# A change to a kernel

A Trainium2 kernel in Tile. Each change is traced through the code before it is run; then its result is given, and at the end why.

## The inputs

From the reference program:

~~~python
D_MODEL = 1024
BATCH = 1
SEQ = 256
DEPTH = 1
D_MIX = D_MODEL
ATTN_WIDTH = D_MIX // 2
CONV_WIDTH = D_MIX - ATTN_WIDTH
N_HEADS = 8
HEAD_DIM = ATTN_WIDTH // N_HEADS
CONV_KERNEL = 31
MOBA_BLOCK = 256
MOBA_TOPK = 3
Q_CHUNK = 64
ROPE_THETA = 10000.0
D_FF = -(-8 * D_MODEL // (3 * 256)) * 256
EPS = 1e-6
D_IN = 3 * ATTN_WIDTH + 2 * CONV_WIDTH
kernel_name = "hymba_conformer_moba_swiglu"
_drawn_inputs = setup_inputs
def setup_inputs(seed: int = 0) -> dict:
    key = jax.random.key(seed)
    ks = jax.random.split(key, 16)
    f32 = jnp.float32
    L = DEPTH
    def nrm(k, shape, scale):
        return jax.random.normal(k, shape, f32) * scale
    return {
        "x": jax.random.normal(ks[0], (BATCH, SEQ, D_MODEL), f32),
        "norm1_g": 1.0 + nrm(ks[1], (L, D_MODEL), 0.02),
        "w_in": nrm(ks[2], (L, D_MODEL, D_IN), D_MODEL ** -0.5),
        "glu_b": nrm(ks[3], (L, 2 * CONV_WIDTH), 0.02),
        "q_norm_g": 1.0 + nrm(ks[4], (L, HEAD_DIM), 0.02),
        "k_norm_g": 1.0 + nrm(ks[5], (L, HEAD_DIM), 0.02),
        "dw_w": nrm(ks[6], (L, CONV_KERNEL, CONV_WIDTH), CONV_KERNEL ** -0.5),
        "dw_b": nrm(ks[7], (L, CONV_WIDTH), 0.02),
        "conv_ln_g": 1.0 + nrm(ks[8], (L, CONV_WIDTH), 0.02),
        "conv_ln_b": nrm(ks[9], (L, CONV_WIDTH), 0.02),
        "w_out": nrm(ks[10], (L, D_MIX, D_MODEL), D_MIX ** -0.5),
        "norm2_g": 1.0 + nrm(ks[11], (L, D_MODEL), 0.02),
        "w_gate": nrm(ks[12], (L, D_MODEL, D_FF), D_MODEL ** -0.5),
        "w_up": nrm(ks[13], (L, D_MODEL, D_FF), D_MODEL ** -0.5),
        "w_down": nrm(ks[14], (L, D_FF, D_MODEL), D_FF ** -0.5),
    }
def setup_inputs(seed=0):
    import zlib
    import numpy as np
    out = dict(_drawn_inputs(seed))
    spreads = {}
    factors = {'norm1_g': 4.977,
     'glu_b': 6.43,
     'q_norm_g': 8.0,
     'k_norm_g': 8.0,
     'dw_b': 9.299,
     'conv_ln_g': 19.186,
     'conv_ln_b': 19.161,
     'norm2_g': 4.096}
    for name, (base, spread) in spreads.items():
        noise = np.random.default_rng([zlib.crc32(name.encode()), seed]).standard_normal(out[name].shape)
        drawn = base * np.exp(spread * noise) if base else spread * noise
        out[name] = __import__('jax').numpy.asarray(drawn.astype(out[name].dtype))
    for name, factor in factors.items():
        out[name] = (out[name] * factor).astype(out[name].dtype)
    return out
~~~

## The kernel

This version passes the check below.

~~~python
from contextlib import ExitStack
import numpy as np
import concourse.bass as bass
import concourse.tile as tile
from concourse import mybir
F32 = mybir.dt.float32
F32R = mybir.dt.float32r
I32 = mybir.dt.int32
BF16 = mybir.dt.bfloat16
AF = mybir.ActivationFunctionType
ALU = mybir.AluOpType
AX = mybir.AxisListType
P = 128
D = 1024
T = 256
NT = T // P
KT = D // P
W = 512
H = 8
HD = 64
FF = 2816
NF = FF // P
TAPS = 31
EPS = 1e-6
NB = 47
BW = 2048
PIECE = 1024
WRAP = 60
R3 = 2 * WRAP + 1
COLS = 2 * P + 2 * WRAP
WARM = 18
RAW = 4
WGT = 7
LEAD = 4
HEAD_EXP = 1
HF_WAIT = 3
LN_WAIT = 2
NORM_WAIT = 3
CG_STEP = 6
SQ_STEP = 10
SPECTRA = 21
PW_GAP = 3
K_GAP = 2
Q_GAP = 2
QT_WAIT = 2
KT_WAIT = 3
S_WAIT = 4
GLU0_WAIT = 3
L1 = 8
L2 = 28
W_FIRST = 1
SWAP = 31
SS_WAIT = 4
RES_WAIT = 0
TURN_WAIT = 2
EVICT = 1
LAST = 4
SUMS_WAIT = 6
WIDTHS = (W, W, W, T, W, W)
STARTS = (0, 512, 1024, 1536, 1792, 2304)
SHARED = (1, 4, 5)
HOMES = ("big_h", "big_l", "side")
FIRST_TURN = 3
def _order():
    chunk = lambda c: [("g", c, z, kh, a) for z in range(2) for kh in range(2) for a in range(2)]
    rows = lambda a, b: [("f", f) for f in range(a, b)]
    order = [("g", 0, z, kh, a) for kh in range(2) for z in range(2) for a in range(2)]
    def stage(c, others):
        for j in range(8):
            if j < 7:
                order.append(("s", c, j))
            order.append(others[j])
    stage(1, chunk(2))
    order.extend(("h", 3, 0, kh, a) for kh in range(2) for a in range(2))
    stage(4, rows(0, 8))
    stage(5, rows(8, 16))
    return order + rows(16, NF)
def _plan():
    base = 14
    block = {}
    for c, width in enumerate(WIDTHS):
        for z in range(2 if width == W else 1):
            for kh in range(2):
                block[c, z, kh] = base
                base += 1
    loads, sources, homes = list(range(2, 14)), [], {}
    for i in range(14):
        sources += [(i, 0, None, ()), (i, 1, None, (("load",),))]
    quarters = [[block[c, z, kh] for z in range(2) for kh in range(2)] for c in SHARED]
    for n, (b11, b21, b12, b22) in enumerate(quarters):
        for j, b in enumerate((b11, b12, b22)):
            homes[b] = HOMES[(n + j) % 3]
    for kind, *unit in _order():
        if kind != "s":
            i, a = (base + unit[0] // 2, unit[0] % 2) if kind == "f" else (block[tuple(unit[:3])], unit[3])
            if a == 0:
                loads.append(i)
            sources.append((i, a, None, (("load",),) if a else ()))
            continue
        c, j = unit
        n = SHARED.index(c)
        b11, b21, b12, b22 = quarters[n]
        after = (None,) * 4 if n + 1 == len(SHARED) else quarters[n + 1]
        i, add, more, then = ((b11, None, None, None), (b11, b12, (b12, b22), None), (b11, b22, (b11, b21), None),
                              (b21, None, None, "load"), (b12, None, None, after[0]), (b22, None, None, after[2]),
                              (b11, None, None, after[3]))[j]
        if i == b21:
            loads.append(i)
        for a in range(2):
            acts = (("add",) + more,) if more else ()
            if a and then is not None:
                acts += (("load",),) if then == "load" else (("home", then),)
            sources.append((i, a, add, acts))
    return loads, sources, homes, quarters[0]
def _round12(a):
    i = np.ascontiguousarray(a, np.float32).view(np.uint32).astype(np.uint64)
    i = (i + 0x7FF + ((i >> 12) & 1)) & ~np.uint64(0xFFF)
    return i.astype(np.uint32).view(np.float32)
def _parts(a):
    hi = _round12(a)
    return np.stack([hi, a - hi], 1)
def _constants():
    def odd(n, at):
        ang = np.pi * ((np.arange(n // 2)[None, :] * 2 + 1) * np.asarray(at)[:, None] % (2 * n)) / n
        return np.cos(ang), np.sin(ang)
    c, s = odd(T, np.arange(T))
    fwd = _parts(np.concatenate([c, -s], 1).astype(np.float32).reshape(NT, P, T).transpose(1, 0, 2))
    inv = np.zeros((3, P, T))
    inv[0], inv[1] = 2 / T * c.T, -2 / T * s.T
    wrapped = np.arange(TAPS - 1)
    c, s = (2 / WRAP * a.T for a in odd(WRAP, TAPS - 1 + wrapped))
    inv[2, :R3 - 1, :TAPS - 1] = np.concatenate([c, -c, -s, -s], 0)
    inv[2, R3 - 1, :P] = 1
    inv = _parts(inv.astype(np.float32).transpose(1, 0, 2))
    c, s = odd(WRAP, wrapped)
    ends = np.zeros((32, R3 - 1), np.float32)
    ends[32 - len(wrapped):] = np.concatenate([c, -s, c, -s], 1)
    hi = _round12(ends)
    ends = np.concatenate([hi, ends - hi, hi], 0)
    lag = TAPS - 1 - np.arange(TAPS)
    (c, s), (cw, sw) = odd(T, lag), odd(WRAP, lag)
    fw = np.concatenate([c, -s, cw, -sw, -sw, cw], 1).astype(np.float32)
    hi = _round12(fw)
    taps = np.zeros((96, COLS + P), np.float32)
    taps[0:TAPS, :COLS], taps[32:32 + TAPS, :COLS], taps[64:64 + TAPS, :COLS] = hi, hi, fw - hi
    taps[TAPS, COLS:] = taps[32 + TAPS, COLS:] = 1
    out = {"fwd": fwd, "inv": inv, "ends": ends, "taps": taps}
    freq = np.power(np.float32(10000.0), -np.arange(0, HD, 2, dtype=np.float32) / np.float32(HD)).astype(np.float32)
    ang = np.arange(T, dtype=np.float32)[:, None] * freq[None, :]
    cos, sin = np.cos(ang.astype(np.float64)), np.sin(ang.astype(np.float64))
    tab = np.concatenate([cos, cos, -sin, sin], 1).astype(np.float32)
    out["rope"] = np.ascontiguousarray(tab.reshape(NT, P, 2 * HD).transpose(1, 0, 2))
    q, k = np.arange(P)[:, None], np.arange(P)[None, :]
    tri = np.where(k <= q, 0.0, -1e30)
    out["mask"] = np.concatenate([tri, np.zeros((P, P)), tri], 1).astype(np.float32)
    out["ident"] = np.eye(P, dtype=np.float32)
    return out
def keep_order(nc, tc):
    info = lambda: mybir.DependencyInfo(mybir.DependencyClass.NoSync, mybir.DependencyReason.DATA)
    last = {}
    for ins in list(nc.cur_bb.bb.instructions):
        if not hasattr(ins, "engine") or type(ins).__name__.startswith("BassTile"):
            continue
        if ins.engine in last:
            tc.add_manual_dep(ins, last[ins.engine].name, info(), reason="order")
        last[ins.engine] = ins
def build(nc, tc, t):
    with ExitStack() as ctx:
        _build(nc, tc, t, ctx)
    keep_order(nc, tc)
def _build(nc, tc, t, ctx):
    pool = lambda name, bufs=1, **kw: ctx.enter_context(tc.tile_pool(name=name, bufs=bufs, **kw))
    const = pool("const")
    keep = pool("keep")
    raw = pool("raw", RAW)
    wgt = pool("wgt", WGT)
    psum = pool("psum", 1, space=bass.MemoryType.PSUM)
    early_ctx = ExitStack()
    early = early_ctx.enter_context(tc.tile_pool(name="early", bufs=1))
    def mm_bank(name, cols=512):
        return psum.tile([P, cols], F32, name=name, tag="mm", bufs=4)
    def t_bank(name, tag="t"):
        return psum.tile([P, 512], F32, name=name, tag=tag, bufs=2)
    def work(name, tag, bufs, shape=(P, W), dt=F32):
        return early.tile(list(shape), dt, name=name, tag=tag, bufs=bufs)
    def put(pl, name, shape, eng=nc.sync, **kw):
        tl = pl.tile(shape, F32, name="c_" + name, **kw)
        eng.dma_start(tl, t[name])
        return tl
    heads3 = lambda ap: ap.rearrange("p (h d) -> p h d", h=H)
    tasks = []
    now = [0]
    def spawn(gen, wait=0):
        tasks.append([now[0] + wait, gen])
    def step():
        for task in list(tasks):
            while task in tasks and task[0] <= now[0]:
                try:
                    task[0] = now[0] + next(task[1])
                except StopIteration:
                    tasks.remove(task)
        now[0] += 1
    blocks, pieces = {}, []
    loads, sources, homes, first_shared = _plan()
    def load(i):
        if i in homes:
            pl = late_pool[0] if homes[i] == "side" else keep
            r = pl.tile([P, BW], F32, name=f"raw{i}", tag=homes[i])
        else:
            r = raw.tile([P, BW], F32, name=f"raw{i}", tag="raw")
        nc.sync.dma_start(r, t["w"][i - 2])
        blocks[i] = r
    def load_next():
        if loads:
            load(loads.pop(0))
    def split(dst, src, eng):
        nc.scalar.activation(dst[0], src, AF.Copy)
        eng.tensor_tensor(dst[1], src, dst[0].bitcast(F32), op=ALU.subtract)
    def new_piece():
        j = len(pieces)
        pieces.append([wgt.tile([P, PIECE], F32R, name=f"w{s}{j}", tag="w" + s) for s in "hl"])
        return pieces[-1], j
    waiting = []
    late_pool = [None]
    cut = lambda a: slice(a * PIECE, (a + 1) * PIECE)
    def feed(upto):
        while len(pieces) <= min(upto + 1, len(sources) - 1):
            dst, j = new_piece()
            i, a, add, then = sources[j]
            src = blocks[i][:, cut(a)]
            if add is not None:
                nc.vector.tensor_tensor(src, src, blocks[add][:, cut(a)], op=ALU.add)
            nc.scalar.activation(dst[0], src, AF.Copy)
            waiting.append((dst, src, j))
        while waiting and waiting[0][2] <= upto:
            dst, src, j = waiting.pop(0)
            i, a, add, then = sources[j]
            nc.vector.tensor_tensor(dst[1], src, dst[0].bitcast(F32), op=ALU.subtract)
            for what, *args in then:
                if what == "load":
                    load_next()
                elif what == "home":
                    load(args[0])
                else:
                    to, more = args
                    nc.gpsimd.dma_start(blocks[to][:, cut(a)], t["w"][more - 2][:, cut(a)], accum_op=ALU.add)
    def wpart(j, a):
        return [p[:, a * W:(a + 1) * W] for p in pieces[j]]
    def wtile(col, width):
        j, c = divmod(col, PIECE)
        return [p[:, c:c + width] for p in pieces[j]]
    def mm3(out, lhs, rhs, start, stop):
        nc.tensor.matmul(out, lhs[0], rhs[0], start=start, stop=False)
        nc.tensor.matmul(out, lhs[0], rhs[1], start=False, stop=False)
        nc.tensor.matmul(out, lhs[1], rhs[0], start=False, stop=stop)
    def seed(y, v):
        nc.vector.tensor_scalar(y.bitcast(I32), v.bitcast(I32), -0.5, 0x5F3759DF, op0=ALU.mult, op1=ALU.add)
    def newton(y, v, a):
        for _ in range(3):
            nc.gpsimd.tensor_tensor(a, y, y, op=ALU.mult)
            nc.gpsimd.tensor_tensor(a, a, v, op=ALU.mult)
            nc.gpsimd.tensor_scalar(a, a, -0.5, 1.5, op0=ALU.mult, op1=ALU.add)
            nc.gpsimd.tensor_tensor(y, y, a, op=ALU.mult)
    def rsqrt(pl, v, n, name):
        y = pl.tile([P, n], F32, name=name)
        a = pl.tile([P, n], F32, name=name + "a")
        seed(y, v)
        for _ in range(3):
            nc.vector.scalar_tensor_tensor(a, y, -0.5, y, op0=ALU.mult, op1=ALU.mult)
            nc.vector.tensor_tensor(a, a, v, op=ALU.mult)
            nc.vector.scalar_tensor_tensor(y, a, 1.5, y, op0=ALU.add, op1=ALU.mult)
        return y
    zeros = const.tile([P, T], BF16, name="zeros")
    nc.vector.memset(zeros, 0.0)
    one = const.tile([P, 1], F32, name="one")
    nc.vector.memset(one, 1.0)
    table = const.tile([P, 1], F32, name="table")
    g1 = put(const, "g1", [P, KT], nc.scalar)
    nc.scalar.activation(table, one, AF.Sigmoid)
    xT, w0 = [], []
    for j in range(KT // 2):
        r = raw.tile([P, BW], F32, name=f"first{j}", tag="raw")
        for kt in range(2):
            row = r[:, kt * (W + T):(kt + 1) * (W + T)]
            nc.sync.dma_start(row, t["first"][2 * j + kt])
            w0.append(row[:, 0:W])
            xT.append(row[:, W:])
    warm = t_bank("warm")
    for _ in range(WARM):
        nc.tensor.matmul(warm[:, 0:T], zeros[:, 0:P], zeros, start=True, stop=True)
    xh = keep.tile([P, KT, T], F32R, name="xh", tag="big_h")
    xl = keep.tile([P, KT, T], F32R, name="xl", tag="big_l")
    def split_x(kt):
        nc.scalar.activation(xh[:, kt, :], xT[kt], AF.Copy, scale=g1[:, kt:kt + 1])
        yield
        nc.vector.scalar_tensor_tensor(xl[:, kt, :], xT[kt], g1[:, kt:kt + 1], xh[:, kt, :].bitcast(F32),
                                       op0=ALU.mult, op1=ALU.subtract)
        yield
    def split_w(dst, src):
        nc.scalar.activation(dst[0], src, AF.Copy)
        yield
        nc.vector.tensor_tensor(dst[1], src, dst[0].bitcast(F32), op=ALU.subtract)
        yield
    xtok = []
    def load_xtok(i):
        xtok.append(early.tile([P, D], F32, name=f"xtok{i}", tag=("hh", "hl")[i]))
        nc.sync.dma_start(xtok[i], t["xtok"][i])
    for kt in range(KT):
        if kt % 2 == 0:
            dst, _ = new_piece()
        sl = slice(kt % 2 * W, kt % 2 * W + W)
        both = [split_x(kt), split_w([p[:, sl] for p in dst], w0[kt])]
        if kt < W_FIRST:
            both.reverse()
        for _ in range(2):
            for s in both:
                next(s)
        if kt == 1:
            load_next()
            rope = put(early, "rope", [P, NT, 2 * HD])
            gqk = put(early, "gqk", [P, 2, 2 * HD])
        elif kt == 3:
            load_next()
            load_xtok(0)
        elif kt == 5:
            load_xtok(1)
            load_next()
    ident = put(const, "ident", [P, P])
    load_next()
    taps = put(early, "taps", [96, COLS + P], tag="Y", bufs=3)
    dwr = early.tile([96, W], F32, name="dwr", tag="Y", bufs=3)
    nc.sync.dma_start(dwr, t["dw_w"])
    mask = put(early, "mask", [P, 3 * P])
    G = {}
    spans = ((0, P), (P, P), (2 * P, R3 - 1))
    spl = (slice(0, P), slice(P, 3 * P))
    v = early.tile([P, NT + 2 * NT * H], F32, name="v")
    c = early.tile([P, NT + 2 * NT * H], F32, name="c")
    ca = early.tile([P, NT + 2 * NT * H], F32, name="ca")
    v1e = early.tile([P, NT], F32, name="v1e")
    nk = NT * H
    early_part, late_part = slice(0, nk + NT), slice(nk + NT, None)
    by_head = lambda a: {1: a[:, 0:nk].rearrange("p (i h) -> p i h", i=NT),
                         0: a[:, late_part].rearrange("p (i h) -> p i h", i=NT)}
    mq, cqk, rstd1 = by_head(v), by_head(c), c[:, nk:nk + NT]
    sums = early.tile([P, NT, 2], F32, name="sums1")
    cg = early.tile([P, 2, NT, 2 * HD], F32, name="cg")
    def tables_task():
        nc.vector.tensor_tensor(cg, rope[:, None].to_broadcast([P, 2, NT, 2 * HD]),
                                gqk[:, :, None, :].to_broadcast([P, 2, NT, 2 * HD]), op=ALU.mult)
        yield SQ_STEP - CG_STEP
        for i in range(NT):
            for a in range(2):
                sq = work(f"sqx{i}{a}", "sqx", 1)
                nc.scalar.activation(sq, xtok[i][:, a * W:(a + 1) * W], AF.Square, accum_out=sums[:, i, a:a + 1])
        x = v[:, nk:nk + NT]
        nc.gpsimd.tensor_tensor(x, sums[:, :, 0], sums[:, :, 1], op=ALU.add)
        nc.gpsimd.tensor_scalar(x, x, 1.0 / D, EPS, op0=ALU.mult, op1=ALU.add)
        nc.gpsimd.tensor_scalar(v1e, x, EPS, None, op0=ALU.mult)
        yield 2
        G["glub"] = put(early, "glub", [P, 2, W])
        G["cols"] = put(const, "cols", [P, 16])
    def spectra_task():
        tapr = G["tapr"] = early.tile([96, COLS + P], F32R, name="tapr")
        nc.scalar.activation(tapr, taps, AF.Copy)
        dws = G["dws"] = early.tile([96, W], F32R, name="dws")
        nc.scalar.activation(dws, dwr, AF.Copy)
        nc.vector.tensor_tensor(dws[32:64, :], dwr[32:64, :], dws[32:64, :].bitcast(F32), op=ALU.subtract)
        yield PW_GAP
        Ws = G["Ws"] = early.tile([P, 3, W], F32, name="Ws")
        for j, (o, n) in enumerate(spans):
            b = t_bank(f"pw{j}")
            nc.tensor.matmul(b[:n, :], tapr[:, o:o + n], dws, start=True, stop=True)
            nc.scalar.activation(Ws[:n, j, :], b[:n, :], AF.Copy)
            yield 1
    def rope_half(bank, z, i, name):
        hw = HD // 2
        p3 = heads3(bank)
        t1, t2 = (work(f"{name}t{a}{i}", "tmp", 6) for a in "12")
        t23 = heads3(t2)
        tab = lambda a, b: cg[:, z, i, None, a:b].to_broadcast([P, H, b - a])
        nc.vector.tensor_tensor(heads3(t1), p3, tab(0, HD), op=ALU.mult)
        nc.vector.tensor_tensor(t23[:, :, :hw], p3[:, :, hw:], tab(HD, HD + hw), op=ALU.mult)
        nc.vector.tensor_tensor(t23[:, :, hw:], p3[:, :, :hw], tab(HD + hw, 2 * HD), op=ALU.mult)
        sq = work(f"{name}sq{i}", "sq", 2)
        nc.scalar.activation(sq, bank, AF.Square)
        nc.vector.tensor_tensor(t1, t1, t2, op=ALU.add)
        return t1, lambda: nc.vector.tensor_reduce(mq[z][:, i, :], heads3(sq), axis=AX.X, op=ALU.add)
    def root(part):
        seed(c[:, part], v[:, part])
        newton(c[:, part], v[:, part], ca[:, part])
    def mean_square(z):
        for i in range(NT):
            nc.vector.tensor_scalar(mq[z][:, i, :], mq[z][:, i, :], 1.0 / HD, v1e[:, i:i + 1], op0=ALU.mult, op1=ALU.add)
    def k_task(banks):
        kr, totals = [], []
        for i in range(NT):
            t1, total = rope_half(banks[i], 1, i, "k")
            kr.append(t1)
            totals.append(total)
            yield K_GAP
        G["kr"] = kr
        for total in totals:
            total()
        mean_square(1)
        root(early_part)
    def transposed(rs, dst, name):
        for i in range(NT):
            b = t_bank(f"{name}T{i}").rearrange("p (a q) -> p a q", a=4)
            for a in range(4):
                nc.tensor.transpose(b[:, a, :], rs[i][:, a * P:(a + 1) * P], ident)
            nc.scalar.activation(dst[:, :, i * P:(i + 1) * P], b, AF.Copy)
            yield 1
    def first_norm():
        nc.vector.tensor_reduce(v[:, 0:NT], sums, axis=AX.X, op=ALU.add)
        nc.vector.tensor_scalar(v[:, 0:NT], v[:, 0:NT], 1.0 / D, EPS, op0=ALU.mult, op1=ALU.add)
        G["v1e"] = early.tile([P, NT], F32, name="v1e")
        nc.vector.tensor_scalar(G["v1e"], v[:, 0:NT], EPS, None, op0=ALU.mult)
    def q_task(banks):
        kqT = keep.tile([P, 2, 4, T], F32, name="kqT", tag="x2T")
        G["kT"], G["qT"] = kqT[:, 0], kqT[:, 1]
        qr, totals = [], []
        for i in range(NT):
            t1, total = rope_half(banks[i], 0, i, "q")
            totals.append(total)
            qr.append(t1)
            if i == 0:
                yield Q_GAP
        spawn(transposed(qr, G["qT"], "q"), QT_WAIT)
        yield 1
        for i in range(NT):
            r3 = heads3(G["kr"][i])
            nc.vector.tensor_tensor(r3, r3, cqk[1][:, i, :, None].to_broadcast([P, H, HD]), op=ALU.mult)
        spawn(transposed(G["kr"], G["kT"], "k"), KT_WAIT)
        yield 1
        for total in totals:
            total()
        mean_square(0)
        root(late_part)
        G["scq"] = early.tile([P, NT, H], F32, name="scq")
        nc.gpsimd.tensor_scalar(G["scq"], cqk[0], HD ** -0.5, None, op0=ALU.mult)
        for name, shape in (("fwd", [P, 2, NT, T]), ("ends", [96, R3 - 1]), ("inv", [P, 2, 3, T])):
            tl = early.tile(shape, F32R, name=name)
            nc.gpsimd.dma_start(tl, t[name])
            G[name] = tl if name == "ends" else (tl[:, 0], tl[:, 1])
        yield S_WAIT
        G["sums"] = early.tile([P, NT, H], F32, name="sums")
        G["pT"] = [None] * H
        for j in range(H // 2):
            spawn(pair_task(j), 3 * j)
    def pair_task(j):
        banks = [t_bank(f"S{2 * j + a}", "s") for a in range(2)]
        for out, q, k in ((slice(0, P), slice(0, P), slice(0, P)), (slice(P, 3 * P), slice(P, T), slice(0, T))):
            for a in range(2):
                rows = slice(a * HD, (a + 1) * HD)
                nc.tensor.matmul(banks[a][:, out], G["qT"][rows, j, q], G["kT"][rows, j, k], start=True, stop=True)
        for a in range(2):
            spawn(head_task(2 * j + a, banks[a], a), 1)
        yield 0
    def head_task(h, S, odd):
        sm = work(f"sm{h}", "sm", 3, shape=(P, 3 * P))
        mx = work(f"mx{h}", "mx", 4, shape=(P, NT))
        for i in range(NT):
            nc.vector.tensor_tensor_reduce(out=sm[:, spl[i]], in0=S[:, spl[i]], in1=mask[:, spl[i]], op0=ALU.add,
                                           op1=ALU.max, scale=1.0, scalar=-3e38, accum_out=mx[:, i:i + 1])
        bi = work(f"bi{h}", "bi", 4, shape=(P, NT))
        scq = G["scq"]
        nc.vector.scalar_tensor_tensor(bi, mx, -1.0, scq[:, :, h], op0=ALU.mult, op1=ALU.mult)
        yield HEAD_EXP + odd
        p = work(f"p{h}", "p", 3, shape=(P, 3 * P))
        s = G["sums"][:, :, h]
        for i in range(NT):
            nc.scalar.activation(p[:, spl[i]], sm[:, spl[i]], AF.Exp, bias=bi[:, i:i + 1], scale=scq[:, i, h:h + 1],
                                 accum_out=s[:, i:i + 1])
        if h == H - 1:
            nc.scalar.activation(table, one, AF.Silu)
        yield 1
        rec = work(f"rec{h}", "rec", 2, shape=(P, NT))
        nc.vector.reciprocal(rec, s)
        for i in range(NT):
            nc.vector.tensor_scalar(p[:, spl[i]], p[:, spl[i]], rec[:, i:i + 1], 1.0, op0=ALU.mult, op1=ALU.mult)
        yield 2
        b = t_bank(f"pT{h}")
        for a in range(3):
            nc.tensor.transpose(b[:, a * P:(a + 1) * P], p[:, a * P:(a + 1) * P], ident)
        G["pT"][h] = work(f"pTs{h}", f"pTs{h}", 1, shape=(P, 3 * P))
        nc.scalar.activation(G["pT"][h], b[:, 0:3 * P], AF.Copy)
    def gate_task(banks):
        G["sg"] = early.tile([P, NT, W], F32, name="sgt", tag="sg")
        us = []
        for i in range(NT):
            u = work(f"ug{i}", "tmp", 6)
            nc.vector.scalar_tensor_tensor(u, banks[i], rstd1[:, i:i + 1], G["glub"][:, 1, :], op0=ALU.mult, op1=ALU.add)
            us.append(u)
        yield 2
        for i in range(NT):
            nc.scalar.activation(G["sg"][:, i, :], us[i], AF.Sigmoid)
        nc.scalar.activation(table, one, AF.Exp)
    def conv_task(banks):
        hh = early.tile([P, NT, W], F32R, name="hh", tag="hh")
        hl = early.tile([P, NT, W], F32R, name="hl", tag="hl")
        us = []
        for i in range(NT):
            u = work(f"ua{i}", "tmp", 6)
            nc.vector.scalar_tensor_tensor(u, banks[i], rstd1[:, i:i + 1], G["glub"][:, 0, :], op0=ALU.mult, op1=ALU.add)
            nc.vector.tensor_tensor(u, u, G["sg"][:, i, :], op=ALU.mult)
            nc.scalar.activation(hh[:, i, :], u, AF.Copy)
            us.append(u)
            if i:
                nc.vector.tensor_tensor(hl[:, 0, :], us[0], hh[:, 0, :].bitcast(F32), op=ALU.subtract)
            yield 1
        nc.vector.tensor_tensor(hl[:, 1, :], us[1], hh[:, 1, :].bitcast(F32), op=ALU.subtract)
        tail = early.tile([96, W], F32R, name="tail")
        for a, part in enumerate((hh, hh, hl)):
            nc.gpsimd.dma_start(tail[32 * a:32 * a + 32, :], part[96:, 1, :])
        yield HF_WAIT
        fwd = G["fwd"]
        hf = []
        def spectrum(j):
            o, n = spans[j]
            b = t_bank(f"hf{j}", "s")
            for i in range(NT):
                mm3(b[:n, :], [f[:, i, o:o + n] for f in fwd], (hh[:, i, :], hl[:, i, :]), i == 0, i == NT - 1)
            hf.append(b)
        for j in range(2):
            spectrum(j)
            yield 1
        Ws = G["Ws"]
        Y = [work(f"Y{j}", "Y", 3) for j in range(3)]
        nc.sync.dma_start(Y[2][R3 - 1:R3, :], t["dw_b"])
        for j in range(2):
            pa, pb = (work(f"y{a}{j}", "tmp", 6) for a in "ab")
            nc.vector.tensor_tensor(pa, hf[0], Ws[:, j, :], op=ALU.mult)
            nc.vector.tensor_tensor(pb, hf[1], Ws[:, 1 - j, :], op=ALU.mult)
            nc.vector.tensor_tensor(Y[j], pa, pb, op=(ALU.subtract, ALU.add)[j])
        def third():
            b = t_bank("hf2")
            hf.append(b)
            nc.tensor.matmul(b[:R3 - 1, :], G["ends"], tail, start=True, stop=True)
            nc.vector.tensor_tensor(Y[2][:R3 - 1, :], hf[2][:R3 - 1, :], Ws[:R3 - 1, 2, :], op=ALU.mult)
        G["third"] = third
        while "vs" not in G:
            yield 1
        yh = early.tile([P, 3, W], F32R, name="yh", tag="hh")
        yl = early.tile([P, 3, W], F32R, name="yl", tag="hl")
        G["ys"] = [(yh[:n, j, :], yl[:n, j, :]) for j, n in enumerate((P, P, R3))]
        for j in range(3):
            n = P if j < 2 else R3
            split(G["ys"][j], Y[j][:n, :], nc.vector)
    def ln_task():
        inv = G["inv"]
        st = early.tile([P, NT, 6], F32, name="st")
        mv = early.tile([P, NT, 2], F32, name="mv")
        vv = early.tile([P, NT], F32, name="vv")
        cv = [t_bank(f"cv{i}", "s") for i in range(NT)]
        for j in range(2):
            mm3(cv[1], [m[:, j, P:] for m in inv], G["ys"][j], j == 0, False)
        nc.tensor.matmul(cv[1], G["tapr"][:, COLS:], G["dws"], start=False, stop=True)
        for j in range(3):
            mm3(cv[0], [m[:P if j < 2 else R3, j, :P] for m in inv], G["ys"][j], j == 0, j == 2)
        yield 1
        for i in (1, 0):
            nc.vector.bn_stats(st[:, i, :], cv[i])
            nc.vector.bn_aggr(mv[:, i, :], st[:, i, :])
        nc.vector.tensor_scalar(vv, mv[:, :, 1], EPS, None, op0=ALU.add)
        lr = rsqrt(early, vv, NT, "lr")
        nb = early.tile([P, NT], F32, name="nb")
        nc.vector.scalar_tensor_tensor(nb, mv[:, :, 0], -1.0, lr, op0=ALU.mult, op1=ALU.mult)
        yield 3
        yn = []
        for i in range(NT):
            y = work(f"yn{i}", "tmp", 6)
            nc.scalar.activation(y, cv[i], AF.Identity, bias=nb[:, i:i + 1], scale=lr[:, i:i + 1])
            yn.append(y)
        yield LN_WAIT
        cs = early.tile([P, 4, T], F32, name="cs", tag="sg")
        mixh, mixl = G["mix"]
        lng, lnb = G["cols"][:, 8:12], G["cols"][:, 12:16]
        for a2 in range(2):
            b = t_bank(f"cT{a2}").rearrange("p (a q) -> p a q", a=2)
            for a in range(2):
                for i in range(NT):
                    c = 2 * a2 + a
                    nc.tensor.transpose(b[:, a, i * P:(i + 1) * P], yn[i][:, c * P:(c + 1) * P], ident)
            for a in range(2):
                c = 2 * a2 + a
                nc.scalar.activation(cs[:, c, :], b[:, a, :], AF.Silu, scale=lng[:, c:c + 1], bias=lnb[:, c:c + 1])
            sl = slice(4 + 2 * a2, 6 + 2 * a2)
            split((mixh[:, sl, :], mixl[:, sl, :]), cs[:, 2 * a2:2 * a2 + 2, :], nc.vector)
    spawn(tables_task(), CG_STEP)
    spawn(spectra_task(), SPECTRA)
    after = (k_task, q_task, gate_task, conv_task, None)
    unit = 0
    for chunk in range(5):
        banks = [mm_bank(f"p{chunk}{i}") for i in range(NT)]
        for kt in range(KT):
            step()
            feed(unit // 2 + 1 if unit < L1 else (unit + 3) // 2 if unit < L2 else unit // 2 + 3)
            w = wtile(unit * W, W)
            unit += 1
            sls = [slice(i * P, (i + 1) * P) for i in range(NT)]
            order = [(i, a) for i in range(NT) for a in range(3)]
            if W_FIRST < unit <= SWAP:
                order = [(0, 0), (0, 2), (1, 0), (1, 2), (0, 1), (1, 1)]
            for i, a in order:
                nc.tensor.matmul(banks[i], (xh, xh, xl)[a][:, kt, sls[i]], w[a % 2], start=kt == 0 and a == 0,
                                 stop=kt == KT - 1 and a == 2 - (order[-1][1] == 1))
        if after[chunk]:
            spawn(after[chunk](banks))
    vs = G["vs"] = early.tile([P, NT, W], F32, name="vs", tag="sg")
    nc.scalar.activation(vs[:, 0, :], banks[0], AF.Copy, scale=rstd1[:, 0:1])
    nc.scalar.activation(vs[:, 1, :], banks[1], AF.Copy, scale=rstd1[:, 1:2])
    G["third"]()
    mix = G["mix"] = [keep.tile([P, KT, T], F32R, name="mix" + s, tag="big_" + s) for s in "hl"]
    O = [None, None]
    for pair in range(H // 2):
        step()
        if pair % 2 == 0:
            O[pair // 2] = mm_bank(f"O{pair // 2}").rearrange("p (a q) -> p a q", a=2)
        for i in range(NT):
            for odd in range(2):
                h = 2 * pair + odd
                o = O[pair // 2][odd * HD:(odd + 1) * HD, pair % 2, i * P:]
                nc.tensor.matmul(o, vs[:, i, h * HD:(h + 1) * HD], G["pT"][h][:, i * T:i * T + T - i * P],
                                 start=i == 0, stop=i == 1)
        if pair % 2:
            sl = slice(pair - 1, pair + 1)
            split([m[:, sl, :] for m in mix], O[pair // 2], nc.vector)
    spawn(ln_task())
    x2 = keep.tile([P, NT, D], F32, name="x2", tag="x2T")
    for i in range(NT):
        nc.sync.dma_start(x2[:, i, :], t["xtok"][i])
    ffn = {"r": None}
    tok = lambda i: slice(i * P, (i + 1) * P)
    ticks = [0]
    def product(bank, lhs, w, start, stop, on=False):
        for a, (l, r) in enumerate(((lhs[0], w[0]), (lhs[0], w[1]), (lhs[1], w[0]))):
            nc.tensor.matmul(bank, l, r, start=start and a == 0, stop=stop and a == 2, skip_group_check=on)
        ticks[0] += 1
        if ticks[0] % 2 == 0:
            step()
    po = {}
    sums2 = const.tile([P, NT, 2], F32, name="sums2")
    def residual_task(i, n):
        cols = slice(n * W, n * W + W)
        nc.vector.tensor_tensor(x2[:, i, cols], po[i, n], x2[:, i, cols], op=ALU.add)
        sq = ffn["late"].tile([P, W], F32, name=f"sq{i}{n}", tag="sum", bufs=4)
        nc.scalar.activation(sq, x2[:, i, cols], AF.Square, accum_out=sums2[:, i, n:n + 1])
        yield 0
    def turn_task(n):
        g2 = G["cols"][:, 0:8]
        turned = []
        for a2 in range(2):
            b = t_bank(f"x2T{n}{a2}").rearrange("p (a q) -> p a q", a=2)
            for a in range(2):
                k = 4 * n + 2 * a2 + a
                for i in range(NT):
                    nc.tensor.transpose(b[:, a, tok(i)], x2[:, i, k * P:(k + 1) * P], ident)
            for a in range(2):
                k = 4 * n + 2 * a2 + a
                nc.scalar.activation(ffn["h"][:, k, :], b[:, a, :], AF.Copy, scale=g2[:, k:k + 1])
                nc.vector.scalar_tensor_tensor(ffn["l"][:, k, :], b[:, a, :], g2[:, k:k + 1],
                                               ffn["h"][:, k, :].bitcast(F32), op0=ALU.mult, op1=ALU.subtract)
                turned.append((k, b[:, a, :]))
        for k, b in turned:
            nc.scalar.activation(ffn["full"][:, k, :], b, AF.Copy, scale=g2[:, k:k + 1])
        yield 0
    step()
    at = 20
    for k in range(4):
        feed(at + LEAD)
        for i in range(NT):
            for n in range(2):
                if k == 0:
                    po[i, n] = mm_bank(f"po{i}{n}")
                product(po[i, n], [m[:, k, tok(i)] for m in mix], wpart(at, n), k == 0, False)
        at += 1
    early_ctx.close()
    late = ffn["late"] = late_pool[0] = pool("late")
    xg = late.tile([P, 2, KT, T], F32R, name="g2")
    ffn["h"], ffn["l"] = xg[:, 0], xg[:, 1]
    ffn["full"] = late.tile([P, KT, T], F32, name="full", tag="side")
    for n in range(2):
        for i in range(NT):
            for k in range(4):
                if i == 0 and k % 2 == 0:
                    feed(at + k // 2 + LEAD)
                product(po[i, n], [m[:, 4 + k, tok(i)] for m in mix], wpart(at + k // 2, k % 2), False, k == 3)
            spawn(residual_task(i, n), RES_WAIT)
            if n and i == 0:
                spawn(turn_task(0))
        at += 2
    spawn(turn_task(1), TURN_WAIT)
    acts = late.tile([P, 2, NF, T], F32R, name="act")
    load(first_shared[0])
    load(first_shared[2])
    def norm2_task():
        v2 = late.tile([P, NT], F32, name="v2")
        nc.vector.tensor_tensor(v2, sums2[:, :, 0], sums2[:, :, 1], op=ALU.add)
        nc.vector.tensor_scalar(v2, v2, 1.0 / D, EPS, op0=ALU.mult, op1=ALU.add)
        ffn["r"] = rsqrt(late, v2, NT, "rstd2")
        yield 0
    def silu(name, src, i, width=W):
        s = late.tile([P, W], F32, name=name, tag="sf", bufs=3)
        nc.scalar.activation(s[:, :width], src, AF.Silu, scale=ffn["r"][:, i:i + 1])
        return s
    def turned(c, i, u, nf):
        b = t_bank(f"aT{c}{i}").rearrange("p (a q) -> p a q", a=4)
        for a in range(nf):
            nc.tensor.transpose(b[:, a, :], u[:, a * P:(a + 1) * P], ident)
        f0 = STARTS[c] // P
        hi, lo = (acts[:, z, f0:f0 + nf, tok(i)] for z in range(2))
        nc.scalar.activation(hi, b[:, 0:nf, :], AF.Copy)
        yield 1
        nc.vector.tensor_tensor(lo, b[:, 0:nf, :], hi.bitcast(F32), op=ALU.subtract)
    def times(c, i, src, s, width=W):
        u = late.tile([P, W], F32, name=f"ac{c}{i}", tag="ac", bufs=2)
        nc.vector.scalar_tensor_tensor(u[:, :width], src, ffn["r"][:, i:i + 1], s[:, :width],
                                       op0=ALU.mult, op1=ALU.mult)
        return u
    def gate2_task(c, banks, width):
        ffn["s", c] = [silu(f"sf{c}{i}", banks[i][:, :width], i, width) for i in range(NT)]
        yield 0
    def up2_task(c, banks, width):
        ups = []
        for i in range(NT):
            ups.append(times(c, i, banks[i][:, W - width:] if width < W else banks[i], ffn["s", c][i], width))
            yield 1
        yield 0 if c else FIRST_TURN
        for i in range(NT):
            yield from turned(c, i, ups[i], width // P)
    def part(name):
        return late.tile([P, W], F32, name=name, tag="sum", bufs=4)
    more = late.tile([P, 2, 2, 4, P], F32R, name="xs")
    spare = [acts[:, z, NF - 4:, :].rearrange("p f (b q) -> p (f b) q", b=2).rearrange("p (s k) q -> p s k q", s=2)
             for z in range(2)]
    xs = [[(spare[z], more[:, z])[j // 2][:, j % 2] for j in range(4)] for z in range(2)]
    def xsums_task():
        a = ffn["full"]
        A11, A12, A21, A22 = (a[:, 4 * kh:4 * kh + 4, tok(i)] for i in range(NT) for kh in range(2))
        s = [part(f"xs{j}").rearrange("p (k q) -> p k q", k=4) for j in range(4)]
        for j, (p, q, op) in enumerate(((A21, A22, ALU.subtract), (s[0], A11, ALU.subtract),
                                        (A11, A21, ALU.subtract), (A12, s[1], ALU.add))):
            nc.vector.tensor_tensor(s[j], p, q, op=op)
        load(first_shared[3])
        yield 1
        for j in range(4):
            nc.scalar.activation(xs[0][j], s[j], AF.Copy)
        yield 2
        for j in range(4):
            nc.vector.tensor_tensor(xs[1][j], s[j], xs[0][j].bitcast(F32), op=ALU.subtract)
            yield 1
    S = {}
    def copied(name, bank):
        S[name] = part(name)
        nc.scalar.activation(S[name], bank, AF.Copy)
        yield 0
    def gate_first(c, bank):
        g = part(f"c11{c}")
        nc.vector.tensor_tensor(g, bank, S["s1"], op=ALU.add)
        yield 1
        S["g0"] = silu(f"sg0{c}", g, 0)
    def up_first(c, V):
        u = part(f"c12{c}")
        nc.vector.tensor_tensor(u, V, S["s2"], op=ALU.subtract)
        u = times(c, 0, u, S["g0"])
        yield 2
        yield from turned(c, 0, u, 4)
    def up_second(c, bank):
        S["u1"] = part(f"c22{c}")
        nc.vector.tensor_tensor(S["u1"], S["s5"], bank, op=ALU.subtract)
        yield 0
    def gate_second(c, bank):
        g = silu(f"sg1{c}", bank, 1)
        yield 1
        u = times(c, 1, S["u1"], g)
        yield 2
        yield from turned(c, 1, u, 4)
    g = (ffn["h"], ffn["l"])
    block = lambda kh, i: [[z[:, 4 * kh + k, tok(i)] for z in g] for k in range(4)]
    xsum = lambda j: [[z[j][:, k, :] for z in xs] for k in range(4)]
    U, V, Wb, banks = {}, {}, {}, {}
    def plain_unit(c, z, kh, half):
        if kh == half == 0:
            banks[z] = [mm_bank(f"fg{c}{z}{i}") for i in range(NT)]
        for k in (2 * half, 2 * half + 1):
            for i in range(NT):
                product(banks[z][i], [a[:, 4 * kh + k, tok(i)] for a in g], wpart(at, k % 2),
                        kh == k == 0, kh == 1 and k == 3)
        if kh == half == 1:
            if WIDTHS[c] == W:
                spawn((gate2_task, up2_task)[z](c, banks[z], W), EVICT)
            else:
                spawn(gate2_task(c, banks[0], T), EVICT)
                spawn(up2_task(c, banks[0], T), EVICT + 1)
    def shared_unit(c, j):
        if j == 0:
            U[c], V[c] = (t_bank(f"{n}{c}", "s") for n in "UV")
        if j == 3:
            Wb[c] = t_bank(f"W{c}")
        lhs = (lambda: block(0, 0), lambda: xsum(0), lambda: xsum(1), lambda: block(1, 0), lambda: xsum(2),
               lambda: xsum(3), lambda: block(1, 1))[j]()
        bank = (U, V, U, Wb, U, V, U)[j][c]
        start = j in (0, 1, 3)
        for k in range(4):
            if k == 2:
                feed(at + 1 + LEAD)
            product(bank, lhs[k], wpart(at + k // 2, k % 2), start and k == 0, k == 3, not start)
        spawn((lambda: copied("s1", U[c]), lambda: copied("s5", V[c]), lambda: copied("s2", U[c]),
               lambda: gate_first(c, Wb[c]), lambda: up_second(c, U[c]), lambda: up_first(c, V[c]),
               lambda: gate_second(c, U[c]))[j](), EVICT)
    pd = {}
    def row(f, i, n, w):
        if f == 0:
            pd[i, n] = mm_bank(f"pd{i}{n}")
        product(pd[i, n], [acts[:, z, f, tok(i)] for z in range(2)], w, f == 0, f == NF - 1)
    spawn(norm2_task(), SS_WAIT)
    spawn(xsums_task(), SUMS_WAIT)
    last = {}
    for kind, *unit in _order():
        feed(at + LEAD)
        if kind in "gh":
            plain_unit(*unit)
        elif kind == "s":
            shared_unit(*unit)
            at += 1
        elif unit[0] < NF - LAST:
            for i in range(NT):
                for n in range(2):
                    row(unit[0], i, n, wpart(at, n))
        else:
            last[unit[0]] = at
        at += 1
    for i in range(NT):
        for n in range(2):
            for f in range(NF - LAST, NF):
                row(f, i, n, wpart(last[f], n))
            o = late.tile([P, W], F32, name=f"o{i}{n}", tag="sum", bufs=4)
            nc.vector.tensor_tensor(o, pd[i, n], x2[:, i, n * W:n * W + W], op=ALU.add)
            nc.sync.dma_start(t["out"][i][:, n * W:n * W + W], o)
def _layout(a):
    A = {k: np.asarray(v) for k, v in a.items()}
    x = A["x"][0]
    w_in = A["w_in"][0]
    chunks = [w_in[:, 512:1024], w_in[:, 0:512], w_in[:, 2048:2560], w_in[:, 1536:2048], w_in[:, 1024:1536]]
    parts = []
    for c in chunks:
        c = c.reshape(2, 4, P, W).transpose(0, 2, 1, 3)
        parts.append(c.reshape(2, P, BW))
    wo = A["w_out"][0].reshape(2, 4, P, 2, W)
    parts.append(wo[0].reshape(2, 2, P, D).transpose(0, 2, 1, 3).reshape(2, P, BW))
    parts.append(wo[1].transpose(2, 1, 0, 3).reshape(2, P, BW))
    gate, up = (A[n][0].reshape(2, 4, P, FF) for n in ("w_gate", "w_up"))
    cut = lambda w, kh, a, b: w[kh, :, :, a:b].transpose(1, 0, 2)
    for a, width in zip(STARTS, WIDTHS):
        if width == W:
            for w in (gate, up):
                for kh in range(2):
                    parts.append(cut(w, kh, a, a + W).reshape(1, P, BW))
        else:
            for kh in range(2):
                both = np.concatenate([cut(w, kh, a, a + width) for w in (gate, up)], 2)
                parts.append(both.reshape(1, P, BW))
    parts.append(A["w_down"][0].reshape(NF // 2, 2, P, D).transpose(0, 2, 1, 3).reshape(NF // 2, P, BW))
    colize = lambda v: v.reshape(-1, P).T
    rep = lambda v: np.broadcast_to(v, (P,) + v.shape)
    gqk = []
    for n in ("q_norm_g", "k_norm_g"):
        g = A[n][0]
        gqk.append(np.concatenate([g, g[32:], g[:32]]))
    return {
        "w": np.concatenate(parts, 0)[2:],
        "first": np.concatenate([w_in[:, 512:1024].reshape(KT, P, W), x.T.reshape(KT, P, T)], 2),
        "xtok": x.reshape(NT, P, D),
        "g1": colize(A["norm1_g"][0]),
        "cols": np.concatenate([colize(A["norm2_g"][0]), colize(A["conv_ln_g"][0]), colize(A["conv_ln_b"][0])], 1),
        "glub": rep(A["glu_b"][0].reshape(2, W)),
        "gqk": rep(np.stack(gqk)),
        "dw_w": np.tile(np.concatenate([A["dw_w"][0], A["dw_b"]], 0), (3, 1)),
        "dw_b": A["dw_b"],
    }
def kernel(**inputs):
    import concourse.bacc as _bacc
    from concourse.bass_utils import run_bass_kernel_spmd as _run
    arrays = {**_layout(inputs), **_constants()}
    nc = _bacc.Bacc("TRN2", target_bir_lowering=False, num_devices=1)
    arrays = {k: np.ascontiguousarray(v) for k, v in arrays.items()}
    t = {k: nc.dram_tensor(k, v.shape, mybir.dt.from_np(v.dtype), kind="ExternalInput").ap() for k, v in arrays.items()}
    t["out"] = nc.dram_tensor("out", (NT, P, D), F32, kind="ExternalOutput").ap()
    with tile.TileContext(nc) as tc:
        build(nc, tc, t)
    r = _run(nc, [arrays], core_ids=[0])
    o = np.asarray(r.results[0]["out"])
    return np.ascontiguousarray(o).reshape(1, T, D)
~~~

## The check

Each version is built for the chip and then run in the instruction-level simulator with its race detector on. The run must end, and the outputs must be finite and agree with the reference within bounds. A version can fail by a data race, a semaphore race, a deadlock, NaN or inf, wrong values, a read of memory that it has not written, or a refusal by the build. The simulator fills memory that was never written with NaN and refuses most reads of bytes that still belong to an earlier tile. Tile gives a tile its slot at its first write; tiles of one tag take their slots in the order in which the code first writes them, while other ready work may be reordered; a deadlock over slots is found when the kernel is built.

## Change 1, to the kernel above

~~~diff
--- before.py
+++ after.py
@@ -58,23 +58,30 @@
 SUMS_WAIT = 6
 WIDTHS = (W, W, W, T, W, W)
 STARTS = (0, 512, 1024, 1536, 1792, 2304)
-SHARED = (1, 4, 5)
+SHARED = (1, 2, 4, 5)
+BY_DMA = (('T4', 'T6'), ('T4', 'T6'), ('T4', 'T6'), ('T4', 'T6'))
 HOMES = ("big_h", "big_l", "side")
 FIRST_TURN = 3
+STAGES = (
+    (None, ('A',), ''),
+    (1, ('h', '0', '2'), 'psppspspspspsps'),
+    (2, ('12', '4'), 'spspspspsss'),
+    (4, ('6', '8'), 'spspspspsss'),
+    (5, ('10', '14'), 'sspsspspsps'),
+    (None, ('16', '18', '20'), ''),
+)
 def _order():
-    chunk = lambda c: [("g", c, z, kh, a) for z in range(2) for kh in range(2) for a in range(2)]
-    rows = lambda a, b: [("f", f) for f in range(a, b)]
-    order = [("g", 0, z, kh, a) for kh in range(2) for z in range(2) for a in range(2)]
-    def stage(c, others):
-        for j in range(8):
-            if j < 7:
-                order.append(("s", c, j))
-            order.append(others[j])
-    stage(1, chunk(2))
-    order.extend(("h", 3, 0, kh, a) for kh in range(2) for a in range(2))
-    stage(4, rows(0, 8))
-    stage(5, rows(8, 16))
-    return order + rows(16, NF)
+    units = {"A": [("g", 0, z, kh, a) for kh in range(2) for z in range(2) for a in range(2)],
+             "h": [("h", 3, 0, kh, a) for kh in range(2) for a in range(2)]}
+    for c in (1, 2, 4, 5):
+        units[f"g{c}"] = [("g", c, z, kh, a) for z in range(2) for kh in range(2) for a in range(2)]
+    order = []
+    for c, others, turns in STAGES:
+        plain = iter([u for o in others for u in (units[o] if o in units else [("f", int(o)), ("f", int(o) + 1)])])
+        shared = iter(range(7))
+        order.extend(("s", c, next(shared)) if turn == "s" else next(plain) for turn in turns)
+        order.extend(plain)
+    return order
 def _plan():
     base = 14
     block = {}
@@ -101,13 +108,16 @@
         n = SHARED.index(c)
         b11, b21, b12, b22 = quarters[n]
         after = (None,) * 4 if n + 1 == len(SHARED) else quarters[n + 1]
-        i, add, more, then = ((b11, None, None, None), (b11, b12, (b12, b22), None), (b11, b22, (b11, b21), None),
-                              (b21, None, None, "load"), (b12, None, None, after[0]), (b22, None, None, after[2]),
-                              (b11, None, None, after[3]))[j]
+        dma = BY_DMA[n]
+        add = {1: b12, 2: b22, 4: b22, 6: b21}.get(j) if f"T{j}" not in dma else None
+        i = (b11, b11, b11, b21, b12, b22, b11)[j]
+        more = [("add", b, x) for t, b, x in {0: [("T1", b11, b12)], 1: [("T2", b11, b22), ("T4", b12, b22)],
+                                              2: [("T6", b11, b21)]}.get(j, []) if t in dma]
+        then = (None, None, None, "load", after[0], after[2], after[3])[j]
         if i == b21:
             loads.append(i)
         for a in range(2):
-            acts = (("add",) + more,) if more else ()
+            acts = tuple(more)
             if a and then is not None:
                 acts += (("load",),) if then == "load" else (("home", then),)
             sources.append((i, a, add, acts))
@@ -810,10 +820,11 @@
                lambda: gate_first(c, Wb[c]), lambda: up_second(c, U[c]), lambda: up_first(c, V[c]),
                lambda: gate_second(c, U[c]))[j](), EVICT)
     pd = {}
+    rows = [unit[1] for unit in _order() if unit[0] == "f"]
     def row(f, i, n, w):
-        if f == 0:
+        if f == rows[0]:
             pd[i, n] = mm_bank(f"pd{i}{n}")
-        product(pd[i, n], [acts[:, z, f, tok(i)] for z in range(2)], w, f == 0, f == NF - 1)
+        product(pd[i, n], [acts[:, z, f, tok(i)] for z in range(2)], w, f == rows[0], f == rows[-1])
     spawn(norm2_task(), SS_WAIT)
     spawn(xsums_task(), SUMS_WAIT)
     last = {}
@@ -824,7 +835,7 @@
         elif kind == "s":
             shared_unit(*unit)
             at += 1
-        elif unit[0] < NF - LAST:
+        elif unit[0] not in rows[-LAST:]:
             for i in range(NT):
                 for n in range(2):
                     row(unit[0], i, n, wpart(at, n))
@@ -833,7 +844,7 @@
         at += 1
     for i in range(NT):
         for n in range(2):
-            for f in range(NF - LAST, NF):
+            for f in rows[-LAST:]:
                 row(f, i, n, wpart(last[f], n))
             o = late.tile([P, W], F32, name=f"o{i}{n}", tag="sum", bufs=4)
             nc.vector.tensor_tensor(o, pd[i, n], x2[:, i, n * W:n * W + W], op=ALU.add)
~~~

### Trace

1. Hunks in order.
- Constants: `SHARED` gains chunk 2, `BY_DMA` has four rows, and `STAGES` drives the order.
- `_order`: rebuilt from turn strings. It sets which piece of `sources` each unit takes, hence the `raw`, `wh`/`wl`, `mm`, `s` and `t` slots.
- `_plan`: `i`, `add`, `more`, `then` are computed anew; they touch the home tags `big_h`, `big_l`, `side` and the accumulating DMAs.
- `row`: start and stop flags of the `pd` banks follow `rows[0]` and `rows[-1]`.
- Main loop and tail: the deferred rows are `rows[-LAST:]`.

2. Does each turn string use exactly its units? Stage 1, `'psppspspspspsps'`, has 7 s and 8 p; the plain units are four h and f0 to f3. `'spspspspsss'` has 7 s and 4 p, with f12,13,4,5 and then f6,7,8,9. `'sspsspspsps'` has 7 s and 4 p, with f10,11,14,15. The tail is f16 to f21. All 22 rows occur once; `rows[0]` is 0, `rows[-1]` is 21, and `rows[-4:]` is 18 to 21. `next(plain)` never runs dry.

3. Do the new plan tuples match the old ones? With T4 and T6 by DMA: j=1 has `add`=b12 and `more`=[("add", b12, b22)]; j=2 has `add`=b22 and ("add", b11, b21); j=4 and j=6 have `add` None. `i` is b11,b11,b11,b21,b12,b22,b11. This is the old table. Values: b11, b11+b12, b11+b12+b22, b21, b12+b22, b22, and the sum of all four at j=6. `_layout` gives chunk 2 width 512 and four blocks, as for chunk 1.

4. Do homes rotate correctly with four shared chunks? n=0: b11 big_h, b12 big_l, b22 side. n=1: big_l, side, big_h. n=2: side, big_h, big_l. n=3: big_h, big_l, side. At j=4 b12 ends and the next b11 loads: n=2 frees big_h, n=3 b11 wants big_h. At j=5 b22 (big_l) gives way to the next b12 (big_l), and at j=6 b11 (side) to the next b22 (side). If j4's second piece is q, the next s0 starts no earlier than q+5, its s1 at q+7, its s2 at q+9; the loads are issued at q, q+2, q+4. `blocks` is filled in time.

5. Stage 5 puts s0 directly beside s1. Can the in-place add on b11 precede s0's low-part subtraction? The loop calls `feed(at + LEAD)`, a shared unit adds `feed(at + 1 + LEAD)`, and `at` grows by 2 there and by 1 elsewhere, so `upto` always advances by one. When piece p is created, the low parts through p-2 are already issued. s1a0 is p and s0a0 is p-2: its read of b11 comes first.

6. Raw blocks: `loads` is appended in order of first use, and each finished raw block issues one load with four outstanding. A b21 may fall between the two halves of an f block, giving at most two unfinished blocks. The window of 4 suffices. Piece slots: creation reaches at+6 inside a shared unit after `at`'s k=0,1, where slot at-1 is free with 7 buffers; its matmuls were issued earlier.

7. `mm` slots at f0. The order is h1 s0 h2 h3 s1 h4 s2 f0. A's four banks come first; h takes the two gate ones, whose `gate2_task` ran in the preceding units. pd00 and pd01 take the two up banks of A. If `now` is N after h4, s2 runs steps N and N+1 (the gate task at N+1), and f0's first pair ends with N+2, where `up2_task` reads bank 0, then pd10 opens. Its read of bank 1 is at N+3, written after pd11's first matmul. Does that form a cycle? The read is on the vector queue and needs only h4's matmuls and the silu of N+1. Vector work before it (the feed for f0) needs scalar copies into slots released by s2 or earlier. Nothing waits on pd11, so the tensor queue merely waits. After h nothing else asks for `mm`.

8. `s` banks with adjacent shared units. Each unit makes 4 products, two steps, so a task with `EVICT` 1 is issued at the end of the next unit. s4 s5 s6: `up_second` reads U at the end of s5, before s6 writes U. `up_first` reads V at the end of s6. Then s0 of the next chunk opens its U: V's slot is free by then. `gate_second` reads the old U at the end of that s0, before the new V is written in s1. In stage 5, s1 writes V while the copy of U is issued at its end, before s2. The copies of s2 and s5 likewise precede s4 and the second V product.

9. `sum` (4 buffers) takes s1, s5, s2, c11, u1, c12 in that order. c11 consumes s1 before u1 is written, u1 consumes s5, and c12 consumes s2. The next chunk's s1 copy comes at the end of the unit after its s0, with old s1 already read. `S["g0"]` is set two steps after s3, and `up_first` reads it at least five steps after. `sf` and `ac` see no more overlapping holders than three and two. `t`: W1 holds one slot in s3 while aT30 and aT31 alternate in the other; aT31's wait is on a subtraction written just before it.

10. Is any row read before its activations are written? f0..3: chunk 0's second low part is issued at step 8 after A, in s1; f0 comes three units later. f12,13: h's `turned` ends in stage 1. f4: chunk 1's `gate_second` path ends at step 5 after its s6 (s0, f12, s1), and f4 follows s1, f13, s2. f8 stands the same way to chunk 2. f14 comes seven units after chunk 4's end. Last: after chunk 5's s6, f16 and f17 take steps N..N+3. The token-1 transpose is at N+4 and its low part at N+5, inside i=0's eight products of the n=0 and n=1 loops (steps N+4 to N+7), before i=1 reads `tok(1)`. The token-0 half was turned earlier.

11. The operand sums `xs` 0 and 1 lie in acts rows 18 to 21. Their last reader is chunk 5's s2; chunk 5's first `turned` follows s5. Chunk 2 writes rows 8 to 11. No overlap arises.

12. Accuracy: one more chunk of 512 columns goes through the seven-product form, with fp32 additions and the three-term split. Errors per chunk should resemble those of chunks 1, 4 and 5. The bounds are not printed, so a small risk stays.

13. No new tag of SBUF tile or PSUM bank appears.

Weighing: no fault was found. The riskiest access is pd11 opening in stage 1 on the bank that `up2_task` still has to read, closed by the vector read depending on nothing after h4 but the silu already issued. Next is s0 directly after s6, closed by `EVICT = 1` with two steps per unit. The forecast is that the run ends with right values.

Verdict before the run: it passes the check (chance of passing: 88 in 100).

### Result

The version passed the check.

## Why change 1 passed

A near version read memory that it had not written, or went out of bounds:

~~~text
RuntimeError: Attempt to read data for sbuf tensor act_1181 (id: 225) accessed memory that's potentially conflicting with
  - fwd_440 (line 453, 
~~~

From that version to this one:

~~~diff
--- before.py
+++ after.py
@@ -67,7 +67,7 @@
     (1, ('h', '0', '2'), 'psppspspspspsps'),
     (2, ('12', '4'), 'spspspspsss'),
-    (4, ('6', '8', '10'), 'spspspspspsps'),
-    (5, ('14', '16'), 'spspspspsss'),
-    (None, ('18', '20'), ''),
+    (4, ('6', '8'), 'spspspspsss'),
+    (5, ('10', '14'), 'sspsspspsps'),
+    (None, ('16', '18', '20'), ''),
 )
 def _order():
~~~

The order of units decides when a row's activations are written. `product` calls `step()` once per two products, so a shared unit and an f unit each take two steps. Count from chunk 4's last shared unit. `gate_second` starts at step 1 (`EVICT = 1`), multiplies at 2, transposes and copies the high part of rows 14 to 17 for token block 1 at 4, and subtracts the low part at 5.

In the passing version `(5, ('10', '14'), 'sspsspspsps')` places s0, s1, f10, s2, s3, f11 and s4 before f14. That is seven units, 14 steps, so both parts are written.

The near version has `(5, ('14', '16'), 'spspspspsss')`, which places only s0 (steps 0 and 1) before f14. Its products for token block 1 are written before step 3 runs, while the transpose comes at step 4. The code then reads `acts` before any write to those bytes. They last belonged to a tile of the closed `early` pool, which is the message's `act_1181` against `fwd_440`. The message does not give the row, so row 14 is the likely one from the count. Tile tracks dependencies in the order of the code and cannot make a read wait for a write that comes later. The deciding rule is that check's refusal of bytes of an earlier tile.

On a chip. No chip run of this version is shown, and a pass in the simulator leaves that open.

The trace in hindsight. The forecast was right. Step 10 decided it: it tests every row against the write of its activations and puts f14 "seven units after chunk 4's end", which recounts correctly as s0, s1, f10, s2, s3, f11, s4. Its tightest case is the tail: the low part at N+5 against reads of token block 1 that come after N+7. It holds, as does f4 after s0, f12, s1, f13, s2 against step 5. The near version had moved f16 and f17 out of the tail, so row 18 of token block 1 would be read before the transpose at N+4 too; those bytes already hold operand sums, so that would give wrong values and not this message. The weighing named pd11 as the riskiest access, whereas the near version broke on the row order of step 10. The pass settles the accuracy doubt of step 12 for these inputs, and the slot question of step 7 as far as build and simulator go.

To carry over. When units that consume a tile are reordered against delayed tasks that fill it, count the steps from each producer's spawn to its last write, and check that the first reading unit comes after it in the code, for both token blocks.
